# A change to a kernel

A Trainium2 kernel in raw Bass. Each change is traced through the code before it is run; then its result is given, and at the end why.

## The inputs

From the reference program:

~~~python
D_MODEL = 1024
BATCH = 1
SEQ = 512
DEPTH = 2
MEM_LEN = 256
D_FF = 2816
D_CONV = 512
CONV_WIDTH = 31
D_SGU = 512
SGU_GROUPS = 4
SGU_CHUNK = 128
SGU_GROUP_DIM = D_SGU // SGU_GROUPS
NSA_HEADS = 8
NSA_KV_GROUPS = 2
NSA_HEADS_PER_GROUP = NSA_HEADS // NSA_KV_GROUPS
NSA_HEAD_DIM = 64
CMP_LEN = 32
CMP_STRIDE = 16
SEL_BLOCK = 64
TOP_N = 16
WINDOW = 512
Q_BLOCK = 128
X_HEADS = 4
X_HEAD_DIM = 128
N_BRANCHES = 3
NEG_INF = -1e30
FORCE_SCORE = 1e4
EPS = 1e-6
COLS_CONV = 2 * D_CONV
COLS_SGU = 2 * D_SGU
COLS_Q = NSA_HEADS * NSA_HEAD_DIM
COLS_KV = 3 * 2 * NSA_KV_GROUPS * NSA_HEAD_DIM
COLS_NSA_GATE = NSA_HEADS * 3
COLS_MERGE = N_BRANCHES * D_MODEL
IN_COLS = COLS_CONV + COLS_SGU + COLS_Q + COLS_KV + COLS_NSA_GATE + COLS_MERGE
SPLITS = [COLS_CONV,
          COLS_CONV + COLS_SGU,
          COLS_CONV + COLS_SGU + COLS_Q,
          COLS_CONV + COLS_SGU + COLS_Q + COLS_KV,
          COLS_CONV + COLS_SGU + COLS_Q + COLS_KV + COLS_NSA_GATE]
~~~

The reference program's inputs, by name, type and shape:

~~~text
x: float32 [1, 512, 1024]
mem: float32 [1, 256, 1024]
norm_ffn1: float32 [2, 1024]
ffn1_wi: float32 [2, 1024, 5632]
ffn1_wo: float32 [2, 2816, 1024]
norm_mix: float32 [2, 1024]
w_in: float32 [2, 1024, 6424]
conv_w: float32 [2, 31, 512]
conv_b: float32 [2, 512]
conv_ln_g: float32 [2, 512]
conv_ln_b: float32 [2, 512]
conv_out: float32 [2, 512, 1024]
sgu_norm: float32 [2, 512]
sgu_ws: float32 [2, 4, 128, 128]
sgu_b: float32 [2, 4, 128]
sgu_out: float32 [2, 512, 1024]
nsa_q_norm: float32 [2, 64]
nsa_k_norm: float32 [2, 3, 64]
cmp_pe: float32 [2, 2, 32, 64]
cmp_w1: float32 [2, 2, 2048, 64]
cmp_w2: float32 [2, 2, 64, 64]
nsa_out: float32 [2, 512, 1024]
w_out: float32 [2, 1024, 1024]
norm_xattn: float32 [2, 1024]
mem_norm: float32 [2, 1024]
xq: float32 [2, 1024, 512]
xkv: float32 [2, 1024, 1024]
xq_norm: float32 [2, 128]
xk_norm: float32 [2, 128]
xo: float32 [2, 512, 1024]
norm_ffn2: float32 [2, 1024]
ffn2_wi: float32 [2, 1024, 5632]
ffn2_wo: float32 [2, 2816, 1024]
~~~

## The kernel

This version passes the check below. Parts that the changes do not touch are left out, as marked.

~~~python
from contextlib import ExitStack
import concourse.bass as bass
from concourse import mybir
F32 = mybir.dt.float32
F32R = mybir.dt.float32r
BF16 = mybir.dt.bfloat16
ALU = mybir.AluOpType
ACT = mybir.ActivationFunctionType
AX_X = mybir.AxisListType.X
P = 128
EPS = 1e-6
NEG = -1e30
def trunk(nc, x, mem, norm_ffn1, ffn1_wi, ffn1_wo, norm_mix, w_in, conv_w, conv_b, conv_ln_g,
# ... lines 14 to 16 left out
    _, T, D = x.shape
    L = norm_ffn1.shape[0]
# ... lines 19 to 32 left out
    KD = D // P
    KB = DC // P
    TT = T // P
    FT = F // P
# ... lines 37 to 43 left out
    CH = [8, 8, FT - 16]
    FFN = 2 * FT + 3 * KD
    U_MIX = FFN
    U_CONV = U_MIX
    U_KV = U_CONV + 8
# ... lines 49 to 59 left out
    U = U_F2 + FFN
    assert U % 4 == 0
    ctx = ExitStack()
    with ctx:
        def sb(name, shape, dt=F32):
            return ctx.enter_context(nc.sbuf_tensor(name, shape, dt))
# ... lines 66 to 68 left out
        xT = sb("xT", [P, KD, T])
# ... lines 70 to 118 left out
        NP_ROWS = 126
        NPAR = NP_ROWS + 4 * CONV_W
        pall = sb("pall", [P, L + 1, NP_ROWS])
        cwt = sb("cwt", [P, P])
        par = sb("par", [P, NPAR])
# ... lines 124 to 134 left out
        xnat = big[:, :].rearrange("p (a d) -> p a d", a=TT)
# ... lines 136 to 150 left out
        ctab = convb[:, 0:4 * P].rearrange("p (a c) -> p a c", a=4)
        G_F1, G_MIX, G_X, G_MEM, G_F2 = 0, 8, 16, 24, 32
        P_CB, P_LG, P_LB, P_SG = 40, 44, 48, 52
        P_XQ, P_XK, P_NQ, P_NK, P_PE, P_CW = 56, 57, 58, 59, 62, NP_ROWS
        def col(c, rows=slice(0, P)):
            return par[rows, c:c + 1]
        pg = ctx.enter_context(nc.psum_tensor("pg", [P, 4, T], F32))
        pA = ctx.enter_context(nc.psum_tensor("pA", [P, 4, T], F32))
        pS, pT, pO = pA[:, 0:2, :], pA[:, 2, :], pA[:, 3, :]
# ... lines 160 to 217 left out
        def sig(name, per_layer, lead=0):
            rises[name] = (per_layer, lead)
            return ctx.enter_context(nc.semaphore(name))
        def risen(s, layer, n):
            per_layer, lead = rises[s.name]
            return layer * per_layer + (lead + n)
# ... lines 224 to 227 left out
        evac = sig("evac", U, 8)
        gx_h = sig("gx_h", 4 * KD)
        gx_l = sig("gx_l", 4 * KD)
# ... lines 231 to 297 left out
        x_exp = sig("x_exp", 4)
        x_p = sig("x_p", 4)
        xpv = sig("xpv", 4)
        xo_h = sig("xo_h", 4)
        xo_l = sig("xo_l", 4)
        xo_mm = sig("xo_mm", 4)
        xo_ev = sig("xo_ev", 4)
        par_in = sig("par_in", 1)
        cw_tr = sig("cw_tr", 1)
        q_ok = sig("q_ok", PAIRS)
        xk_ok = sig("xk_ok", 2)
        consts = ctx.enter_context(nc.semaphore("consts"))
        pro_ld = [ctx.enter_context(nc.semaphore(f"pro_ld{i}")) for i in range(2)]
        pro_gain = ctx.enter_context(nc.semaphore("pro_gain"))
        gain_tr = ctx.enter_context(nc.semaphore("gain_tr"))
        gain_in = ctx.enter_context(nc.semaphore("gain_in"))
        par_tr = ctx.enter_context(nc.semaphore("par_tr"))
        pro_par = ctx.enter_context(nc.semaphore("pro_par"))
        pro_tr = ctx.enter_context(nc.semaphore("pro_tr"))
        pro_cp = ctx.enter_context(nc.semaphore("pro_cp"))
        fin_tr = ctx.enter_context(nc.semaphore("fin_tr"))
        fin0_tr = sig("fin0_tr", 0)
        fin0_cp = sig("fin0_cp", 0)
        fin_act = ctx.enter_context(nc.semaphore("fin_act"))
        fin_dve = ctx.enter_context(nc.semaphore("fin_dve"))
        FIN = (fin_act, fin_act, fin_dve, fin_act)
        def fin_count(n):
            return FIN[:n + 1].count(FIN[n])
# ... lines 326 to 332 stand in the diff
        BRANCH = (1, 0, 2)
        @block.sync
        def _(sp):
            def k_rows(w):
                return w.rearrange("(k p) c -> p k c", p=P)
            def unit(l, u, i, src, kt=KD):
                s = u % 2
                sp.wait_ge(split_l, risen(split_l, l, u - 1 + 4 * i))
                half = kt // 2
                for h in (1, 0):
                    sp.dma_start(raw[:, s, h * half:(h + 1) * half, :], src(h, half))\
                        .then_inc(landed[s], 16)
            def cols_of(w, c0):
                def src(h, half):
                    return k_rows(w)[:, h * half:(h + 1) * half, c0:c0 + P]
                return src
            def at_col(w, c0, width=P):
                def src(h, half):
                    return k_rows(w)[:, h * half:(h + 1) * half, bass.ds(c0, width)]
                return src
            def param_loads():
                for g, at in ((norm_mix, G_MIX), (norm_xattn, G_X),
                              (mem_norm, G_MEM), (norm_ffn2, G_F2), (conv_b, P_CB),
                              (conv_ln_g, P_LG), (conv_ln_b, P_LB), (sgu_norm, P_SG),
                              (xq_norm, P_XQ), (xk_norm, P_XK)):
                    n = g.shape[1] // P
                    sp.dma_start(ctab[at:at + n, 0:L, :], g.rearrange("l (a b) -> a l b", b=P))\
                        .then_inc(pro_par, 16)
                for half in range(2):
                    cols = slice(half * DH, (half + 1) * DH)
                    for g, at in ((nsa_q_norm.rearrange("l (a c) -> a l c", a=1), P_NQ),
# ... lines 364 to 367 left out
                        sp.dma_start(ctab[at:at + n, 0:L, cols], g).then_inc(pro_par, 16)
# ... lines 369 to 384 left out
            def ffn(l, u, wi, wo, before_last=None):
                ft = 0
                for ch, n in enumerate(CH):
                    if before_last and ch == len(CH) - 1:
                        before_last(l)
                    first = 0
                    if l == 0 and u == 0:
                        unit(l, 0, 0, cols_of(wi, 0))
                        for hf in range(2):
                            for a in range(TT):
                                cols = slice(hf * T, (hf + 1) * T)
                                sp.dma_start(xnat[:, a, cols], x[0, a * P:(a + 1) * P, cols])\
                                    .then_inc(pro_ld[hf], 16)
                        unit(l, 1, 0, cols_of(wi, F))
                        param_loads()
                        unit(l, 2, 0, cols_of(wi, P))
                        unit(l, 3, 0, cols_of(wi, F + P))
                        first = 1
                    with sp.Fori(first, n // 2) as i:
                        for c in range(4):
                            a, b = divmod(c, 2)
                            c0 = i * (2 * P) + (b * F + (ft + a) * P)
                            unit(l, u + c, i, at_col(wi, c0))
                    u += 2 * n
                    rows_ = wo[ft * P:(ft + n) * P, :]
                    with sp.Fori(0, KD // 4) as i:
                        for c in range(4):
                            unit(l, u + c, i, at_col(rows_, i * (4 * P) + c * P), n)
                    u += KD
                    ft += n
            for l in range(L):
                wi1, wo1, wi2, wo2 = ffn1_wi[l], ffn1_wo[l], ffn2_wi[l], ffn2_wo[l]
                win = w_in[l]
                ffn(l, 0, wi1, wo1, small_loads)
                for j in range(4):
                    unit(l, U_CONV + 2 * j, 0, cols_of(win, j * P))
                    unit(l, U_CONV + 2 * j + 1, 0, cols_of(win, DC + j * P))
# ... lines 422 to 480 left out
                ffn(l, U_F2, wi2, wo2)
            sp.wait_ge(fin0_cp, 1)
            for hf in range(2):
                for a in range(TT):
# ... lines 485 to 487 left out
                    sp.dma_start(out[0, a * P:(a + 1) * P, cols], xnat[:, a, cols])\
# ... lines 489 to 491 left out
        def _(pool):
            pool.sem_inc(split_l, risen(split_l, 0, 0))
# ... lines 494 to 536 left out
            for l in range(L):
# ... lines 538 to 562 left out
        def _(pe):
            mm = pe.matmul
            def unit(l, u, i, kt, rh, rl, n=T, before=None, between=None):
                s = u % 4
                pe.wait_ge(split_l, risen(split_l, l, u + 1 + 4 * i))
                pe.wait_ge(evac, risen(evac, l, u - 3 + 4 * i))
                o = pg[:, s, 0:n]
                for k in range(kt):
                    if before:
                        before(k)
                    mm(o, wH[:, s, k, :], rh(k), start=(k == 0), stop=False)
                    if between:
                        between()
                    mm(o, wH[:, s, k, :], rl(k), start=False, stop=False)
                    if between:
                        between()
                    last = mm(o, wL[:, s, k, :], rh(k), start=False, stop=(k == kt - 1))
                    if k == kt - 1:
                        last.then_inc(unit_mm, 1)
                    if between:
                        between()
            def stat(l, s, weights, n=T):
                pe.wait_ge(stat_in, risen(stat_in, l, s + 1 if s < 6 else s))
                mm(pO[:, 0:n], weights[:, :], sacc[:, 0:n], start=True, stop=True)\
                    .then_inc(stat_mm, 1)
            def within(n, piece):
                done = [0]
                def between():
                    done[0] += 1
                    if done[0] == n:
                        piece()
                return between
            gH, gL = (lambda k: gxH[:, k, :]), (lambda k: gxL[:, k, :])
            def norm_ready(l, n):
# ... lines 597 to 602 stand in the diff
                    first = 0
# ... lines 604 to 620 stand in the diff
                            unit(l, u + c, i, KD, gH, gL)
                    u += 2 * n
                    def hid(k):
                        pe.wait_ge(hid_l, risen(hid_l, l, f * FT + ft + k + 1))
# ... lines 625 to 630 stand in the diff
                                for k in range(4):
                                    last = turn(pA[:, a, k * P:(k + 1) * P],
                                                xT[:, k, a * P:(a + 1) * P])
                            last.then_inc(fin0_tr, 1)
                    u += KD
                    ft += n
            def turn(dst, src, k=P):
                return pe.transpose(dst, src, ident[0:k, 0:k])
            pe.sem_inc(unit_mm, risen(unit_mm, 0, 0))
# ... lines 640 to 654 stand in the diff
                    pe.wait_ge(t_free, risen(t_free, l, n + 1))
                    pe.wait_ge(evac, risen(evac, l, U_KV + 4 + 2 * n))
                    for a in range(TT):
                        last = turn(pT[:, a * P:(a + 1) * P], tb[:, n, a * P:(a + 1) * P])
                    last.then_inc(v_tr, 1)
                pe.wait_ge(small, risen(small, l, 16 * 18))
                turn(pA[:, 0, 0:4 * CONV_W], cwt[0:4 * CONV_W, :], 4 * CONV_W).then_inc(cw_tr, 1)
                unit(l, U_CONV, 0, KD, gH, gL, before=norm_ready(l, 1))
                unit(l, U_CONV + 1, 0, KD, gH, gL)
                unit(l, U_CONV + 2, 0, KD, gH, gL, between=within(6, lambda: stat(l, 1, ones)))
                for g in range(GROUPS):
                    last = turn(pT[:, g * P:(g + 1) * P], wsn[:, g, :])
                last.then_inc(ws_tr, 1)
                for j in range(3, 8):
                    unit(l, U_CONV + j, 0, KD, gH, gL)
                for j in range(4):
                    unit(l, U_KV + j, 0, KD, gH, gL)
                unit(l, U_KV + 4, 0, KD, gH, gL, between=within(6, lambda: stat(l, 2, bdon)))
                v_rows(0)
                unit(l, U_KV + 5, 0, KD, gH, gL)
                stat(l, 3, bdon)
                def cmp_ready(k):
                    if k == KD - 1:
                        pe.wait_ge(blk_in, risen(blk_in, l, 1))
                        pe.wait_ge(t_free, risen(t_free, l, 2))
                        pe.wait_ge(stat_rt, risen(stat_rt, l, 4))
                unit(l, U_Q0, 0, KD, gH, gL, before=cmp_ready)
                for i in range(2):
                    for j in range(CMP_LEN):
                        for g in range(KVG):
                            r = slice(g * DH, (g + 1) * DH)
                            last = mm(pA[r, 2 + g, 32 * i:32 * i + NCMP],
# ... lines 687 to 692 left out
                unit(l, U_SGU, 0, KD, gH, gL, before=cmp_mid)
                for g in range(KVG):
                    r = slice(g * DH, (g + 1) * DH)
                    mm(pA[r, 3, 0:NCMP], w2[r, 0, :], hc[r, 0, 0:NCMP], start=True, stop=True)
                for g in range(KVG):
                    r = slice(g * DH, (g + 1) * DH)
                    last = mm(pA[0:NCMP, 3 - g, P:P + DH], hc[r, 1, 0:NCMP],
# ... lines 700 to 721 left out
                def gates_turned():
                    pe.wait_ge(sg_cp, risen(sg_cp, l, 3))
                    pe.wait_ge(ng_sig, risen(ng_sig, l, 1))
                    for a in range(TT):
                        last = turn(pT[:, a * P:(a + 1) * P], hb[:, a * P:(a + 1) * P])
                    last.then_inc(ng_tr, 1)
                def v_turned(c):
# ... lines 729 to 731 left out
                    elif c == 3:
# ... lines 733 to 735 left out
                    for g in range(GROUPS):
                        last = turn(pT[:, g * P:(g + 1) * P], vG[:, g, c * P:(c + 1) * P])
# ... lines 738 to 770 left out
                def t_bank(key):
# ... lines 772 to 776 left out
                    return pT
                def turned(s, g):
# ... lines 779 to 785 left out
                    for x, (b, k) in enumerate(groups(s)[g]):
                        for e in range(KVG):
                            at = slice((2 * x + e) * P, (2 * x + e + 1) * P)
                            if b < 2:
                                last = turn(bank[:, at], probs(s)[:, b, e, k * P:(k + 1) * P])
                            else:
                                last = turn(bank[0:NCMP, at], pc[:, j % 2, e, c, 0:NCMP])
                    last.then_inc(st_mm, 1)
                def values(s, g):
# ... lines 795 to 799 left out
                    elif s % TT == 0 and g == 0:
# ... lines 801 to 824 left out
                def branch(n, between=None):
# ... lines 826 to 831 left out
                    unit(l, branch_unit_of(n), 0, KB, lambda k: hH[:, BR[br] + k, :],
                         lambda k: hL[:, BR[br] + k, :], before=ready if n % 8 == 0 else None,
# ... lines 834 to 847 left out
                def attention(i, p):
# ... lines 849 to 851 left out
                    elif i in EXTRA and p == 3 * EXTRA_AT[i]:
                        middle(EXTRA[i], {"q2": 8, "mean": 9, "var": 10, "q3": 11}[EXTRA[i]])
                    elif p in (1, 8):
                        if i < NS:
                            scores((i, p // 8))
                    elif p == 16:
# ... lines 858 to 877 left out
                for n in range(NS, 24):
# ... lines 879 to 881 left out
                    if n == 21:
                        pe.wait_ge(mem_sc, risen(mem_sc, l, 1))
                        for i in range(4):
                            for k in range(2):
                                for a in range(2):
                                    at = (2 * k + a) * P
                                    kk = 2 * i + k
                                    last = turn(pA[:, i, at:at + P],
# ... lines 890 to 893 left out
                def xv_turned(i):
                    pe.wait_ge(evac, risen(evac, l, U_XKV + 6 + 2 * i))
                    if i == 1:
                        pe.wait_ge(xv_cp, risen(xv_cp, l, 1))
                    for a in range(2):
                        for hh in range(2):
                            last = turn(pT[:, (2 * a + hh) * P:(2 * a + hh + 1) * P],
                                        tb[:, i, hh * M + a * P:hh * M + (a + 1) * P])
                    last.then_inc(xv_tr, 1)
                for h in range(8):
                    unit(l, U_XKV + h, 0, KD, lambda k: memH[:, k, :], lambda k: memL[:, k, :], n=M,
                         before=mem_ready if h == 0 else None)
# ... lines 906 to 911 left out
                for m in range(8):
                    unit(l, U_WO + m, 0, KD, lambda k: merged_tile(hH, gxH, k),
                         lambda k: merged_tile(hL, gxL, k), before=m_ready if m == 0 else None)
# ... lines 915 to 917 left out
                def x_bank(key):
# ... lines 919 to 923 left out
                    return pT
# ... lines 925 to 936 left out
                def x_scores(h):
# ... lines 938 to 941 left out
                    pe.wait_ge(evac, risen(evac, l, U_XQ + h + 1))
# ... lines 943 to 946 left out
                def x_turned(h, a):
                    bank = x_bank((h, a))
                    pe.wait_ge(x_p, risen(x_p, l, h + 1))
                    for c in range(TT):
                        last = turn(bank[:, c * P:(c + 1) * P],
# ... lines 952 to 973 left out
                for j in range(4):
                    unit(l, U_XQ + j, 0, KD, lambda k: xnorm_tile(hH, gxH, k),
                         lambda k: xnorm_tile(hL, gxL, k),
                         before=norm_ready(l, 2) if j == 0 else None,
                         between=every(3, lambda p: beside_queries(j, p)))
                def xo_tile(m, ks):
                    s, at = (U_XO + m // 2) % 4, m % 2 * 4
                    o = pg[:, (U_XO + m) % 4, :]
                    if ks[0] == 0:
                        pe.wait_ge(split_l, risen(split_l, l, U_XO + m // 2 + 1))
                        if m < 4:
                            pe.wait_ge(evac, risen(evac, l, U_XO + m - 3))
# ... lines 986 to 1011 left out
                ffn(l, U_F2, 1, 3, 15)
            pe.wait_ge(evac, risen(evac, L, 0))
            for a in range(TT):
                for k in range(4):
                    last = turn(pg[:, a, k * P:(k + 1) * P], xT[:, 4 + k, a * P:(a + 1) * P])
                last.then_inc(fin_tr, 1)
        @block.scalar
        def _(act):
            made = [0]
            def copy(o, i, **kw):
                return act.activation(o, i, ACT.Copy, **kw)
            def split(l, u, i=0):
                s, n = u % 2, rows_of(u)
                act.wait_ge(landed[s], risen(landed[s], l, 32 * (u // 2 + 1) + 64 * i))
                if u in (U_F2, U_F2 + 1):
                    act.wait_ge(xo_mm, risen(xo_mm, l, 2 * (u - U_F2) + 2))
                elif u == U_F2 + 2:
                    act.wait_ge(unit_mm, risen(unit_mm, l, U_XO + 2))
                else:
                    act.wait_ge(unit_mm, risen(unit_mm, l, u - 3 + 4 * i))
                copy(wH[:, u % 4, 0:n, :], raw[:, s, 0:n, :]).then_inc(split_h, 1)
            def ahead(l, u, i=0):
                if u + 3 < (U + 2 if l < L - 1 else U):
                    assert made[0] == u + 3
                    made[0] += 1
                    split(l, u + 3, i)
            def gx_tile(k):
                return gxH[:, k, :]
            def norm(l, n, gain, dst, u0, late=False, lead=0):
                def high(k):
                    if u0 == U_XO and k < 4:
                        act.wait_ge(xo_ev, risen(xo_ev, l, k + 1))
                    elif u0 == U_XO:
                        act.wait_ge(evac, risen(evac, l, u0 + k - 3))
                    else:
                        act.wait_ge(evac, risen(evac, l, u0 + k + 1))
                    copy(dst(k), xT[:, k, :], scale=col(gain + k)).then_inc(gx_h, 1)
                def square(k):
                    act.wait_ge(sq_used, risen(sq_used, l, KD * n + k - 1))
                    act.activation(sq[:, k % 2, :], xT[:, k, :], ACT.Square).then_inc(sq_done, 1)
                for k in range(KD):
                    if u0 == U_XO:
                        if k == 6:
                            ahead(l, U_XO + 3)
                    else:
                        ahead(l, u0 + k + lead)
                    high(k)
                    if not late:
                        square(k)
                if late:
                    for k in range(KD):
                        square(k)
            def root(l, s, dst, scale, n=T):
                act.wait_ge(stat_mm, risen(stat_mm, l, mm_index(s) + 1))
                act.activation(dst[:, 0:n], pO[:, 0:n], ACT.Sqrt, bias=eps[:, 0:1],
                               scale=scale).then_inc(stat_rt, 1)
            def ffn(l, u, last_norm, lead=0):
                for ch, n in enumerate(CH):
                    start = made[0]
                    with act.Fori(0, n // 2) as i:
                        for c in range(2):
                            ahead(l, u + 2 * c + lead, i)
                            act.wait_ge(evac, risen(evac, l, u + 2 * c + 1 + 4 * i))
                            act.activation(sil, tb[:, 0, :], ACT.Silu).then_inc(silu, 1)
                            ahead(l, u + 2 * c + 1 + lead, i)
                            act.wait_ge(evac, risen(evac, l, u + 2 * c + 2 + 4 * i))
                            copy(hH[:, bass.ds(i * 2 + c, 1), :].rearrange("p a t -> p (a t)"),
                                 hb).then_inc(hid_h, 1)
# ... lines 1080 to 1090 stand in the diff
                            last.then_inc(fin0_cp, 1)
                    u += KD
            act.dma_start(ctab[G_F1:G_F1 + KD, 0:L, :],
                          norm_ffn1.rearrange("l (a b) -> a l b", b=P)).then_inc(pro_gain, 16)
# ... lines 1095 to 1121 stand in the diff
                    ahead(l, U_CONV + 2 * j + 2)
                    conv_gate(j)
                    ahead(l, U_CONV + 2 * j + 3)
                ahead(l, U_KV + 2)
                ahead(l, U_KV + 3)
                root(l, 2, rv, 1.0 / DH)
                ahead(l, U_KV + 4)
                ahead(l, U_KV + 5)
                root(l, 3, rv, 1.0 / DH)
                ahead(l, U_Q0)
                act.wait_ge(cmp1, risen(cmp1, l, 1))
                for g in range(KVG):
                    r = slice(g * DH, (g + 1) * DH)
                    last = act.activation(hc[r, :, 0:NCMP],
                                          pA[r, 2 + g, 0:64].rearrange("p (i n) -> p i n", i=2)
                                          [:, :, 0:NCMP], ACT.Silu)
                last.then_inc(cmp_act, 1)
                for j in range(8):
                    ahead(l, U_SGU + j)
                    if j == 1:
                        root(l, 4, rv, 1.0 / DH, NCMP)
                    if j == 3:
                        root(l, 5, rv, 1.0 / DH)
                    if j == 7:
                        root(l, 6, rv, 1.0 / DS)
                    act.wait_ge(evac, risen(evac, l, U_SGU + j + 1))
                    dst = vG[:, j, :] if j < 4 else uG[:, j - 4, :]
                    act.activation(dst, tb[:, j % 2, :], ACT.Gelu_apprx_tanh).then_inc(gelu, 1)
                    if 1 <= j < 5:
# ... lines 1151 to 1155 left out
                ahead(l, U_Q1)
                ahead(l, U_NG)
                ahead(l, U_NG + 1)
                root(l, 7, rv, 1.0 / DH)
                def v_out(c):
# ... lines 1161 to 1163 left out
                    copy(sq[:, c % 2, :], pT).then_inc(sg_cp, 1)
                def merge_gate(n):
                    t = tb[:, n % 2, :]
                    act.wait_ge(evac, risen(evac, l, gate_unit(n) + 1))
# ... lines 1168 to 1183 left out
                def weighted(s):
                    n = (pair_col(s)[1] + 1) * P
                    act.wait_ge(wt_in, risen(wt_in, l, s + 1))
                    for b in range(2 if s < NS // 2 else 1):
                        for e in range(KVG):
                            t = probs(s)[:, b, e, 0:n]
                            last = copy(t, t, scale=wv[:, s % 2, b, e:e + 1])
                    last.then_inc(p_in, 1)
                def turned_out(s, g):
# ... lines 1193 to 1198 left out
                    copy(pt[0:rows, n % RING, 0:m], pT[0:rows, 0:m]).then_inc(st_out, 1)
                def pair_high(j):
                    if j == 0:
                        copy(hH[:, BR["C"], :], qT[:, 0, :]).then_inc(c_h, 1)
                        return
                    act.wait_ge(pv, risen(pv, l, GRP[last_group(TT * j + TT - 1)] + 1))
                    copy(hH[:, BR["C"] + j, :], pO).then_inc(c_h, 1)
                def conv_high(k):
                    copy(hH[:, BR["A"] + k, :], cacc[:, k, :]).then_inc(br_h, 1)
                v_out(0)
                ahead(l, U_QP2)
# ... lines 1210 to 1212 left out
                ahead(l, U_QP2 + 1)
# ... lines 1214 to 1216 left out
                ahead(l, gate_unit(0))
                exps(0, 0)
                ahead(l, gate_unit(1))
                exps(0, 1)
                act.wait_ge(sg_out, risen(sg_out, l, TT))
                for k in range(KB):
                    copy(hH[:, BR["B"] + k, :], uG[:, k, :]).then_inc(br_h, 1)
                weighted(0)
                merge_gate(0)
                for i in range(1, NS + 1):
                    n = len(groups(i - 1))
                    if i == 5:
                        act.wait_ge(pv, risen(pv, l, GRP[last_group(3)] + 1))
                        copy(qT[:, 0, :], pO).then_inc(o_st, 1)
# ... lines 1231 to 1239 left out
                    ahead(l, branch_unit_of(i - 1))
# ... lines 1241 to 1251 left out
                    ahead(l, gate_unit(i + 1))
# ... lines 1253 to 1274 left out
                def merged_high(m):
# ... lines 1276 to 1278 left out
                    copy(merged_tile(hH, gxH, m), mrg[:, m, :]).then_inc(m_h, 1)
                for m in range(8):
                    if m == 0:
                        pair_high(3)
                    ahead(l, branch_unit_of(NS + m))
# ... lines 1284 to 1287 left out
                    if NS + 2 + m < 24:
                        ahead(l, gate_unit(NS + 2 + m))
# ... lines 1290 to 1297 left out
                    if m == 6:
                        act.wait_ge(unit_mm, risen(unit_mm, l, gate_unit(23) + 1))
                        for i in range(4):
                            act.wait_ge(mem_tr, risen(mem_tr, l, i + 1))
                            for k in range(2):
                                kk = 2 * i + k
                                last = copy(memH[:, kk, :], pA[:, i, k * M:(k + 1) * M],
# ... lines 1305 to 1308 left out
                for h in range(8):
                    ahead(l, U_XKV + h)
# ... lines 1311 to 1317 left out
                def x_square(h):
                    act.wait_ge(evac, risen(evac, l, U_XQ + h + 1))
# ... lines 1320 to 1334 left out
                def x_turned_out(h, a):
# ... lines 1336 to 1338 left out
                    copy(xpt[:, a, :], pT).then_inc(xst_out, 1)
                def x_high(h):
                    act.wait_ge(xpv, risen(xpv, l, h + 1))
                    copy(hH[:, h, :], pO).then_inc(xo_h, 1)
                ahead(l, U_XQ)
                x_square(0)
                ahead(l, U_XQ + 1)
# ... lines 1346 to 1348 left out
                ahead(l, U_XQ + 2)
# ... lines 1350 to 1355 left out
                ahead(l, U_XQ + 3)
# ... lines 1357 to 1359 left out
                ahead(l, U_XO)
# ... lines 1361 to 1371 left out
                ahead(l, U_XO + 1)
                ahead(l, U_XO + 2)
                norm(l, 3, G_F2, gx_tile, U_XO, True)
                ahead(l, U_F2)
                root(l, 15, rstd, 1.0 / D)
                act.wait_ge(par_in, risen(par_in, l, 2))
                ffn(l, U_F2, (4, G_F1, gx_tile) if l < L - 1 else None, 1)
            for a in range(TT):
                if FIN[a] is fin_act:
                    act.wait_ge(fin_tr, a + 1)
                    copy(xnat[:, a, T:2 * T], pg[:, a, :]).then_inc(fin_act, 1)
        @block.vector
        def _(dve):
            TTt, TS, STT = dve.tensor_tensor, dve.tensor_scalar, dve.scalar_tensor_tensor
            def ready(l, u, i=0):
                dve.wait_ge(unit_mm, risen(unit_mm, l, u + 1 + 4 * i))
                return pg[:, u % 4, :]
            def scaled(dst, l, u, by=None):
                bank = ready(l, u)
                return TTt(dst, bank, rstd[:, :] if by is None else by, ALU.mult).then_inc(evac, 1)
# ... lines 1392 to 1397 left out
            def norm(l, n, dH, dL, gain, update, late=False):
                def low(k):
                    dve.wait_ge(gx_h, risen(gx_h, l, KD * n + k + 1))
                    STT(dL(k), xT[:, k, :], col(gain + k), dH(k).bitcast(F32),
                        ALU.mult, ALU.subtract).then_inc(gx_l, 1)
# ... lines 1403 to 1423 left out
                return gxL[:, k, :]
            def residual(l, u, by):
                def update(k):
                    bank = ready(l, u + k)
                    STT(xT[:, k, :], bank, by, xT[:, k, :], ALU.mult, ALU.add).then_inc(evac, 1)
                return update
            def ffn(l, u, f, last_norm):
                ft = 0
                for ch, n in enumerate(CH):
                    with dve.Fori(0, n // 2) as i:
                        for c in range(2):
                            hid = f * FT + ft + c + 1 + 2 * i
                            bank = ready(l, u + 2 * c, i)
                            TTt(tb[:, 0, :], bank, rstd[:, :], ALU.mult).then_inc(evac, 1)
                            dve.wait_ge(silu, risen(silu, l, hid))
                            TTt(sr, sil, rstd[:, :], ALU.mult)
                            dve.drain()
                            bank = ready(l, u + 2 * c + 1, i)
                            TTt(hb, bank, sr, ALU.mult).then_inc(evac, 1)
                            dve.wait_ge(hid_h, risen(hid_h, l, hid))
                            slot = bass.ds(i * 2 + c, 1)
                            flat = "p a t -> p (a t)"
                            TTt(hL[:, slot, :].rearrange(flat), hb,
                                hH[:, slot, :].rearrange(flat).bitcast(F32),
                                ALU.subtract).then_inc(hid_l, 1)
                    u += 2 * n
                    if ch == len(CH) - 1 and last_norm:
                        norm(l, *last_norm, residual(l, u, 0.5))
# ... lines 1452 to 1457 stand in the diff
                for e in range(KVG):
                    dve.memset(islope[e * DH:(e + 1) * DH, j:j + 1],
                               float(DH) ** -0.5 / slope[j + 4 * e])
            dve.memset(pall[:, L, :], 0.0)
            dve.sem_inc(sq_used, risen(sq_used, 0, 0))
            dve.wait_ge(consts, 1)
# ... lines 1464 to 1476 stand in the diff
                if k == 0:
                    dve.tensor_copy(sacc[:, :], sq[:, 0, :]).then_inc(sq_used, 1)
                else:
                    TTt(sacc[:, :], sacc[:, :], sq[:, k % 2, :], ALU.add).then_inc(sq_used, 1)
            stat_given(None)
            def gains():
                TS(g8[:, 0:PAIRS], islope[:, :], col(P_NQ), None, ALU.mult)
                TS(g8[:, PAIRS:PAIRS + 1], col(P_XQ), col(P_XK), float(XDH) ** -0.5, ALU.mult,
                   ALU.mult)
            def par_of(n):
                dve.tensor_copy(par[:, 0:NP_ROWS], pall[:, bass.ds(n, 1), :]
                                .rearrange("p a c -> p (a c)")).then_inc(par_in, 1)
                dve.drain()
# ... lines 1490 to 1503 stand in the diff
                root_of(l, 1, rstd)
                def squares(src, n=T):
                    dve.drain()
                    TTt(sacc[:, 0:n], src, src, ALU.mult)
                    stat_given(None)
                def normed(l, s, x_, g, n=T):
                    root_of(l, s, rv, n)
                    return STT(x_, x_, g, rv[:, 0:n], ALU.mult, ALU.mult)
                taps = [0] * KB
                inputs = []
                banks, held = [pA[:, 1, :], pA[:, 0, :]], {}
                def conv(count, last_held=False):
                    while count and any(taps[j] < CONV_W for j in inputs):
                        for j in [j for j in inputs if taps[j] < CONV_W][:2]:
                            k = taps[j]
                            if not count:
                                continue
                            o = held.get(j, cacc[:, j, :])
                            if k == 0 and banks:
                                held[j] = banks.pop()
                            if j in held and (k == CONV_W - 1 or last_held):
                                banks.append(held.pop(j))
                            to = held.get(j, cacc[:, j, :])
                            w = col(P_CW + j * CONV_W + k)
                            if k == 0:
                                TS(to, cin[:, j, 0:T], w, col(P_CB + j), ALU.mult, ALU.add)
                            else:
                                STT(to, cin[:, j, k:k + T], w, o, ALU.mult, ALU.add)
# ... lines 1532 to 1546 left out
                for j in range(4):
                    scaled(tb[:, 0, :], l, U_CONV + 2 * j)
                    if j == 0:
                        dve.wait_ge(ws_tr, risen(ws_tr, l, 1))
                        TTt(wsT[:, :, :], pT[:, :].rearrange("p (g t) -> p g t", g=4),
# ... lines 1552 to 1555 left out
                    scaled(tb[:, 1, :], l, U_CONV + 2 * j + 1)
# ... lines 1557 to 1562 left out
                for i in range(2):
# ... lines 1564 to 1566 left out
                    pe_ = par[:, P_PE + i * CMP_LEN:P_PE + (i + 1) * CMP_LEN]
# ... lines 1568 to 1572 left out
                def v_copied(n):
                    dve.wait_ge(v_tr, risen(v_tr, l, n + 1))
                    dve.tensor_copy(vt[:, :, 2 * n:2 * n + 2, 0:DH],
                                    pT.rearrange("p (a g c) -> p a g c", a=4, g=2))\
# ... lines 1577 to 1592 left out
                dve.tensor_copy(kcn[:, 0:NCMP], pA[:, 3, 0:NCMP])
                for g in range(KVG):
                    dve.tensor_copy(vcs[0:NCMP, g, 0:DH], pA[0:NCMP, 3 - g, P:P + DH])
# ... lines 1596 to 1602 left out
                for j in range(2, 8):
# ... lines 1604 to 1608 left out
                    elif j == 6:
# ... lines 1610 to 1697 left out
                def branch(n):
# ... lines 1699 to 1702 left out
                    STT(t, tb[:, n % 2, :], 1.0, bank, ALU.add, ALU.mult).then_inc(evac, 1)
# ... lines 1704 to 1723 left out
                TS(gates[:, :, :], pT[:, :].rearrange("p (a c) -> p a c", a=4)[:, :, 0:NG], 0.5,
# ... lines 1725 to 1740 left out
                def middle_out(key):
                    dve.wait_ge(st_mm, risen(st_mm, l, STEP[key] + 1))
                    if key == "mean":
                        last = TS(sil, pT, -1.0 / DC, None, ALU.mult)
                    else:
                        last = TS(rv[:, :], pT, 1.0 / (DC if key == "var" else DH), EPS, ALU.mult,
# ... lines 1747 to 1840 left out
                def memory_low(i):
                    bank = pA[:, i, :]
# ... lines 1843 to 1866 left out
                for h in range(8):
# ... lines 1868 to 1870 left out
                    dve.tensor_copy(dst, bank[:, 0:M]).then_inc(evac, 1)
# ... lines 1872 to 1879 left out
                    if h == 6:
                        dve.wait_ge(xv_tr, risen(xv_tr, l, 1))
                        dve.tensor_copy(vx[:, :, 0:2, :],
                                        pT.rearrange("p (a h c) -> p a h c", a=2, h=2))\
# ... lines 1884 to 1887 left out
                dve.tensor_copy(vx[:, :, 2:4, :],
                                pT.rearrange("p (a h c) -> p a h c", a=2, h=2)).then_inc(xv_cp, 1)
                norm(l, 2, lambda k: xnorm_tile(hH, gxH, k), lambda k: xnorm_tile(hL, gxL, k), G_X,
                     residual(l, U_WO, 0.5))
                def x_query(h):
                    bank = ready(l, U_XQ + h)
                    dve.tensor_copy(qT[:, h, :], bank).then_inc(evac, 1)
                def x_mean(h):
                    dve.wait_ge(xst_mm, risen(xst_mm, l, XSTEP["z", h] + 1))
                    if h == 0:
                        TS(xvar[:, :], pT[:, 0:4], 1.0 / D, EPS, ALU.mult, ALU.add)
# ... lines 1899 to 1901 left out
                    STT(xsc[:, h, :], pT[:, 4:8], 1.0 / XDH, xvar[:, :], ALU.mult, ALU.add)\
# ... lines 1903 to 1945 left out
                def xo_update(k):
# ... lines 1947 to 1950 left out
                    TTt(xT[:, k, :], pg[:, (U_XO + k) % 4, :], xT[:, k, :], ALU.add)\
                        .then_inc(xo_ev if k < 4 else evac, 1)
# ... lines 1953 to 1955 left out
                ffn(l, U_F2, 1, (4, gx_high, gx_low, G_F1) if l < L - 1 else None)
                dve.drain()
            for a in range(TT):
                if FIN[a] is fin_dve:
                    dve.wait_ge(fin_tr, a + 1)
                    dve.tensor_copy(xnat[:, a, T:2 * T], pg[:, a, :]).then_inc(fin_dve, 1)
# ... lines 1962 to 1982 left out
~~~

## The check

Each version is built for the chip and then run in the instruction-level simulator with its race detector on. The run must end, and the outputs must be finite and agree with the reference within bounds. A version can fail by a data race, a semaphore race, a deadlock, NaN or inf, wrong values, a read of memory that it has not written, or a refusal by the build. The simulator fills memory that was never written with NaN and refuses most reads of bytes that still belong to an earlier tile.

## Change 1, to the kernel above

~~~diff
--- before.py
+++ after.py
@@ -326,7 +326,7 @@
         stored = ctx.enter_context(nc.semaphore("stored"))
         pconst = ctx.enter_context(nc.semaphore("pconst"))
         def first_bank(k):
-            return pg[:, k, :] if k < 4 else pA[:, k - 4, :]
+            return pg[:, k - 3, :] if 4 <= k < 7 else pA[:, k % 4 if k < 4 else 0, :]
         block = ctx.enter_context(nc.Block())
         BR = {"B": 4, "A": 0, "C": 4}
         CT = 0
@@ -597,6 +597,21 @@
                 def before(k):
                     pe.wait_ge(gx_l, risen(gx_l, l, KD * n + k + 1))
                 return before
+            def first_turn(k):
+                for a in range(TT):
+                    last = turn(first_bank(k)[:, a * P:(a + 1) * P],
+                                xnat[:, a, k * P:(k + 1) * P])
+                last.then_inc(pro_tr, 1)
+            def first_ready(k):
+                if k == 3:
+                    pe.wait_ge(pro_ld[1], 16 * TT)
+                    first_turn(4)
+                    first_turn(5)
+                if k == 4:
+                    first_turn(6)
+                    pe.wait_ge(pro_cp, 1)
+                    first_turn(7)
+                pe.wait_ge(gx_l, k + 1)
             def ffn(l, u, f, n_norm, s_norm):
                 ft = 0
                 for ch, n in enumerate(CH):
@@ -604,17 +619,12 @@
                     if ch == 0:
                         for c in range(4):
                             unit(l, u + c, 0, KD, gH, gL,
-                                 before=norm_ready(l, n_norm) if c == 0 else None,
+                                 before=(first_ready if l == 0 and f == 0 else
+                                         norm_ready(l, n_norm)) if c == 0 else None,
                                  between=within(14, lambda: stat(l, s_norm, ones))
                                  if c == 1 and s_norm else None)
-                            if c == 1 and s_norm == 0:
+                            if c == (2 if l == 0 else 1) and s_norm == 0:
                                 stat(l, s_norm, ones)
-                            if c == 2 and l == 0 and f == 0:
-                                pe.wait_ge(pro_par, 16 * (10 + 8))
-                                for j in range(L):
-                                    last = turn(pT[:, j * P:j * P + NP_ROWS],
-                                                ctab[0:NP_ROWS, j, :], NP_ROWS)
-                                last.then_inc(par_tr, 1)
                         first = 1
                     with pe.Fori(first, n // 2) as i:
                         for c in range(4):
@@ -625,6 +635,12 @@
                     for m in range(KD):
                         unit(l, u + m, 0, n, lambda k: hH[:, k, :], lambda k: hL[:, k, :],
                              before=hid if m == 0 else None)
+                        if l == 0 and f == 0 and ch == 0 and m == 0:
+                            pe.wait_ge(pro_par, 16 * (10 + 8))
+                            for j in range(L):
+                                last = turn(pT[:, j * P:j * P + NP_ROWS],
+                                            ctab[0:NP_ROWS, j, :], NP_ROWS)
+                            last.then_inc(par_tr, 1)
                         if f == 1 and l == L - 1 and ch == len(CH) - 1 and m == 5:
                             pe.wait_ge(evac, risen(evac, l, u + 4))
                             for a in range(TT):
@@ -640,15 +656,10 @@
             pe.wait_ge(consts, 1)
             pe.wait_ge(pro_gain, 16)
             turn(pT[:, 0:KD], ctab[0:KD, 0, :], KD).then_inc(gain_tr, 1)
-            for k in range(KD):
-                if k % 4 == 0:
-                    pe.wait_ge(pro_ld[k // 4], 16 * TT)
-                if k == 6:
-                    pe.wait_ge(gain_in, 1)
-                for a in range(TT):
-                    last = turn(first_bank(k)[:, a * P:(a + 1) * P],
-                                xnat[:, a, k * P:(k + 1) * P])
-                last.then_inc(pro_tr, 1)
+            pe.wait_ge(gain_in, 1)
+            pe.wait_ge(pro_ld[0], 16 * TT)
+            for k in range(4):
+                first_turn(k)
             for l in range(L):
                 ffn(l, 0, 0, 0, 0)
                 def v_rows(n):
@@ -1080,11 +1091,13 @@
                     made[0] = start + 2 * n
                     u += 2 * n
                     if ch == len(CH) - 1 and last_norm:
+                        if l == 0 and last_norm[0] == 1:
+                            act.wait_ge(par_in, 1)
                         norm(l, *last_norm, u, lead=lead)
                     else:
                         for m in range(KD):
                             ahead(l, u + m + lead)
-                        if lead and ch == len(CH) - 1:
+                        if l == L - 1 and ch == len(CH) - 1:
                             act.wait_ge(fin0_tr, risen(fin0_tr, l, 1))
                             for a in range(TT):
                                 last = copy(xnat[:, a, 0:T], pA[:, a, :])
@@ -1095,27 +1108,43 @@
             act.wait_ge(consts, 1)
             split(0, 0)
             act.wait_ge(gain_in, 1)
-            for k in range(KD):
-                if k == 4:
-                    split(0, 1)
+            def first_high(k):
                 act.wait_ge(pro_tr, k + 1)
                 copy(gxH[:, k, :], first_bank(k), scale=col(G_F1 + k)).then_inc(gx_h, 1)
-                copy(xT[:, k, :], first_bank(k)).then_inc(pro_cp, 1)
+            def first_kept(k):
+                act.wait_ge(gx_l, k + 1)
+                kept = copy(xT[:, k, :], first_bank(k))
+                if k == 0:
+                    kept.then_inc(pro_cp, 1)
+                elif 4 <= k < 7:
+                    kept.then_inc(evac, 1)
+            for k in range(4):
+                first_high(k)
+            first_kept(0)
+            first_high(4)
+            first_high(5)
+            split(0, 1)
+            first_high(6)
+            first_high(7)
+            for k in (4, 5, 6):
+                first_kept(k)
+            split(0, 2)
+            for k in (7, 1, 2, 3):
+                first_kept(k)
             act.drain()
             for k in range(KD):
                 act.wait_ge(sq_used, risen(sq_used, 0, k - 1))
                 act.activation(sq[:, k % 2, :], xT[:, k, :], ACT.Square).then_inc(sq_done, 1)
             for l in range(L):
-                split(l, 2)
+                if l:
+                    split(l, 2)
                 made[0] = 3
+                ahead(l, 0)
                 root(l, 0, rstd, 1.0 / D)
-                if l == 0:
-                    act.wait_ge(par_in, 1)
-                ffn(l, 0, (1, G_MIX, gx_tile))
+                ffn(l, 0, (1, G_MIX, gx_tile), 1)
                 def conv_gate(j):
                     act.wait_ge(evac, risen(evac, l, U_CONV + 2 * j + 2))
                     act.activation(sil, tb[:, 1, :], ACT.Sigmoid).then_inc(conv_sig, 1)
-                ahead(l, U_CONV)
                 ahead(l, U_CONV + 1)
                 root(l, 1, rstd, 1.0 / D)
                 for j in range(4):
@@ -1452,6 +1481,15 @@
                     else:
                         for m in range(KD):
                             residual(l, u, 0.5)(m)
+                            if l == 0 and f == 0 and ch == 0 and m == 0:
+                                dve.wait_ge(par_tr, 1)
+                                dve.tensor_copy(par[:, KD:NP_ROWS], pT[:, KD:NP_ROWS])\
+                                    .then_inc(par_in, 1)
+                                for j in range(1, L):
+                                    dve.tensor_copy(pall[:, j, :], pT[:, j * P:j * P + NP_ROWS])
+                                dve.drain()
+                                gains()
+                                dve.drain()
                     u += KD
                     ft += n
             for j in range(PAIRS):
@@ -1464,13 +1502,11 @@
             dve.wait_ge(gain_tr, 1)
             dve.tensor_copy(par[:, G_F1:G_F1 + KD], pT[:, 0:KD])
             dve.drain().then_inc(gain_in, 1)
-            dve.sem_inc(evac, risen(evac, 0, 0) - 4)
+            dve.sem_inc(evac, risen(evac, 0, 0) - 3)
             for k in range(KD):
-                dve.wait_ge(pro_cp, k + 1)
+                dve.wait_ge(gx_h, k + 1)
                 STT(gxL[:, k, :], first_bank(k), col(G_F1 + k), gxH[:, k, :].bitcast(F32),
                     ALU.mult, ALU.subtract).then_inc(gx_l, 1)
-                if k < 4:
-                    dve.drain().then_inc(evac, 1)
             for k in range(KD):
                 dve.drain()
                 dve.wait_ge(sq_done, k + 1)
@@ -1490,14 +1526,6 @@
                 gains()
             for l in range(L):
                 root_of(l, 0, rstd)
-                if l == 0:
-                    dve.wait_ge(par_tr, 1)
-                    dve.tensor_copy(par[:, KD:NP_ROWS], pT[:, KD:NP_ROWS]).then_inc(par_in, 1)
-                    for j in range(1, L):
-                        dve.tensor_copy(pall[:, j, :], pT[:, j * P:j * P + NP_ROWS])
-                    dve.drain()
-                    gains()
-                    dve.drain()
                 ffn(l, 0, 0, (1, gx_high, gx_low, G_MIX))
                 dve.wait_ge(cw_tr, risen(cw_tr, l, 1))
                 dve.tensor_copy(par[:, NP_ROWS:NPAR], pA[:, 0, 0:4 * CONV_W])
~~~

### Trace

1. The hunks in order.
   - `first_bank`: k=0..3 map to pA[0..3], k=4..6 to pg[1..3], k=7 to pA[0].
   - PE adds `first_turn`/`first_ready`, using pro_ld, pro_tr, pro_cp and gx_l.
   - PE's first unit takes `first_ready`. At l=0, stat 0 moves to after unit 2, and the parameter transpose leaves this place.
   - The parameter transpose reappears after output unit m=0 of chunk 0 (pT = pA[2], par_tr).
   - PE prologue: only transposes 0..3 remain up front, after gain_in.
   - ACT `ffn`: the par_in wait moves ahead of norm 1, and the final-copy condition becomes `l == L - 1`.
   - ACT prologue: `first_high`/`first_kept`, evac raised by ACT, splits 1 and 2 repositioned, ffn1 lead 1, one `ahead(l, U_CONV)` gone.
   - DVE: parameter copies move into ffn chunk 0, evac seeded with −3, and the low parts wait on gx_h.

2. Bank reuse in the prologue.
   - `turn(pT[:, 0:KD]...)` fills pA[2], and DVE copies it, drains and raises gain_in. PE now waits `gain_in, 1` before all transposes, so k=2 overwrites pA[2] safely.
   - k=7 reuses pA[0]. Its readers for k=0 are ACT high(0), DVE low(0) and ACT kept(0).
   - `first_kept(0)` waits gx_l 1, follows high(0) on the ACT queue and raises pro_cp. PE waits `pro_cp, 1` before `first_turn(7)`, so all three reads are over.

3. Can ACT and DVE collide in one bank? For each k, ACT's high copy raises gx_h k+1, DVE's STT waits `gx_h, k + 1` and raises gx_l, and `first_kept(k)` waits `gx_l, k + 1`. The accesses form a chain per bank. While DVE reads bank k, ACT is in another bank: high(1) reads pA[1] during low(0) in pA[0], for example. The PSUM page of the Trainium skill makes even two reads of one bank and quadrant an error, so this chain matters, and it is present for all eight tiles.

4. evac values. The lead is 8, so units 0, 1, 2 and 3 wait for 5, 6, 7 and 8. DVE adds 8 − 3 = 5 once. ACT adds one at kept(4), kept(5), kept(6), giving 6, 7, 8. Those are the tiles in pg[1], pg[2], pg[3], exactly the banks of units 1, 2, 3. Unit 0 uses pg[0], which holds no transpose.
   - Could other increments meet these waits? The 5 precedes DVE's gx_l increments, and kept(4) waits gx_l 5, so seed before ACT is ordered.
   - DVE's first matmul evacuation follows `root_of(l, 0, rstd)`. That needs stat 0, which needs squares issued on ACT after all kept copies and `act.drain()`. It therefore comes after 8. The semaphore has two incrementing engines but one order.

5. Progress of the prologue by hand.
   - ACT: split 0, high 0..3 (pro_tr 1..4), kept 0 (gx_l 1), then high 4 needs pro_tr 5.
   - PE: unit 0 k=0..2 needs gx_l 1..3, which DVE gives after gx_h 1..3. At k=3 it waits pro_ld[1], transposes 4 and 5, then waits gx_l 4. None of this needs ACT beyond high 3.
   - ACT continues: high 4, 5, split 1, high 6 (pro_tr 7). At k=4 PE transposes 6, then has pro_cp 1, then transposes 7 and waits gx_l 5, supplied by low(4) after high(4).
   - Split 1 needs only its weights and old unit_mm counts. SP's unit 1 load is queued after the xnat loads, which wait for nothing on PE.
   - kept 4, 5, 6 need gx_l 5..7; DVE reaches 8 after high 7. Split 2 needs SP's unit 2, which waits `risen(split_l, 0, 1)`, raised from split 0. No cycle appears.

6. Interleaving transposes with the open group in pg[0]. A transpose clears has_written for its own bank only. The interleaved ones go to pg[1], pg[2], pg[3] and pA[0], so pg[0]'s partial sum is intact. `turn` is defined after `ffn` but before any call, so the closure resolves.

7. Does moving stat 0 block anything? At l=0 PE runs units 0, 1, 2, needing splits 0..2 and evac 5, 6, 7, all issued by ACT before its squares. Then stat waits stat_in, from DVE after sq_done 8. stat writes pO = pA[3], and kept(3) precedes the squares. Split 3, in `ahead(l, 0)`, waits only for its weights and for unit_mm at its seed. At l=1 stat stays after unit 1, and splits 0 and 1 come from the prior layer, `split(l, 2)` and `ahead` give 2 and 3.

8. The split count with lead 1.
   - made=3, then `ahead(l, 0)` makes 4. Chunk 0 begins with `ahead(l, 1)`, whose assertion 4 == 1+3 holds. After the loop made = 4+16 = 20, and the first output call is `ahead(l, 17)`: 20 == 20.
   - In the last chunk norm calls `ahead(u0 + k + 1)` for k=0..7, ending with `ahead(U_CONV)` since u0+8 = U_CONV. That is the removed line, and `ahead(U_CONV + 1)` continues correctly.
   - Each earlier split u+4 waits for unit u to finish. In the hidden-unit loop and in norm the evac wait just after needs that anyway, so the shift adds no cycle on PE there. Pool's part is in lines left out.
   - The last chunk (n=6) can copy stale rows of raw under an 8-row loop split. Those rows hold earlier landed data, and the unit only multiplies kt=6 rows.

9. The moved parameter transpose.
   - PE waits pro_par 16·18 after output unit 16, then writes pA[2]. kept(2) and low(2) were ordered before stat 0, which PE passed.
   - DVE performs `residual(l, u, 0.5)(0)`, needing only unit 16, then waits par_tr. PE raises par_tr without waiting for that residual. Unit 20 needs evac of unit 16, already issued. No deadlock.
   - ACT's first reader of new columns is norm 1 with G_MIX, preceded by `act.wait_ge(par_in, 1)`. DVE's readers follow its drain. The prologue uses only G_F1 columns, written by the earlier gain copy.
   - The next printed write to pT is the ws transpose, after units whose evac waits come later than DVE's pT copies.
   - The ctab bytes stay live longer, until output unit 16. SP's `before_last` loads come only at the last chunk, gated through split_l by much later units. Their destination is left out.

10. Remaining reads. xnat's second half is now read inside unit 0, before any hidden tile is produced. `l == L - 1` picks the same final layer, because ffn1's last chunk always has a norm. pro_cp now reaches only 1, and all printed waits on it ask for 1; any wait in left-out lines is not visible.

11. Weighing. The riskiest new access is `first_turn(7)` into pA[0] while tile 0 might still be read. It is closed by `pe.wait_ge(pro_cp, 1)` with `first_kept(0)` behind gx_l 1. The shared evac count is the second, closed by the chain through squares and stat 0. No fault follows from the printed lines, so the forecast is a pass, with residual doubt on unseen lines.

Verdict before the run: it passes the check (chance of passing: 86 in 100).

### Result

The version passed the check. It also gave the right result on a Trainium2 chip.

## Why change 1 passed

A near version failed with a data race:

~~~text
PsumBankConflict: PSUM bank conflict (core 0): Activation READ(pA) and the earlier DVE READ(pA) both use PSUM bank 4, partitions 0-31, and nothing orders them: the earlier instruction is DVE instruction #11 and engine Activation is only synchronized with DVE instructions through #10.
[cut]
~~~

From that version to this one:

~~~diff
--- before.py
+++ after.py
@@ -611,5 +611,4 @@
                     first_turn(6)
                     pe.wait_ge(pro_cp, 1)
-                    pe.wait_ge(gx_l, 1)
                     first_turn(7)
                 pe.wait_ge(gx_l, k + 1)
@@ -1114,6 +1113,5 @@
                 copy(gxH[:, k, :], first_bank(k), scale=col(G_F1 + k)).then_inc(gx_h, 1)
             def first_kept(k):
-                if 4 <= k < 7:
-                    act.wait_ge(gx_l, k + 1)
+                act.wait_ge(gx_l, k + 1)
                 kept = copy(xT[:, k, :], first_bank(k))
                 if k == 0:
~~~

The riskiest place is the early re-read of a first-tile bank. `first_kept(0)` runs on ACT right after the first four high copies, while DVE may still be reading pA[0] in its `STT(gxL[:, k, :], first_bank(k), ...)`. `act.wait_ge(gx_l, k + 1)` keeps it right: DVE raises gx_l when that STT completes.

The near version waited only under `if 4 <= k < 7:`. Its message names an Activation read and an earlier DVE read of pA in PSUM bank 4. With pg in banks 0 to 3, bank 4 is pA[0], the bank of tiles 0 and 7. The pair is likely `first_kept(0)` and the low part of tile 0; the message does not name the tiles. Tiles 1, 2, 3 and 7 lacked the wait too. Tiles 1, 2 and 3 were still ordered, since their copies follow `first_kept(6)`, which waits gx_l 7; tile 7 was not, though no run shows a fault at it.

The deciding rule is in both the message and the Trainium skill's PSUM page: two engines may not use one bank and quadrant unordered, even for two reads.

The `pe.wait_ge(gx_l, 1)` taken out before `first_turn(7)` leaves no gap: `first_ready(0)` already waits `gx_l, k + 1`, and pro_cp now follows gx_l 1.

The trace in hindsight. The forecast was right. Step 3 decided it: it asked whether ACT and DVE reads collide in one bank and closed it for all eight tiles with the wait that the near version lacked for five. One detail of step 7 is false: it says that evac 5, 6 and 7 are all issued by ACT, but the 5 is DVE's seed, as step 4 has it; its conclusion stands, since the seed comes before the squares too. The recount of step 4 holds: a seed of 5, then 6, 7, 8 from tiles 4, 5, 6, against waits of 5 to 8. The recount of step 8 holds too: 4 + 16 = 20 = 17 + 3. Steps 8, 9 and 10 partly rested on left-out lines: Pool's part, where the `before_last` loads land, and other pro_cp waits. The pass, in the simulator and on the chip, shows no failure from these for this run.

To carry over. When a second engine's re-read of a PSUM bank is moved earlier, check that it waits on the other engine's completed read of that same bank, for every tile index, since two unordered reads also conflict.
